# A change to a kernel

A Trainium2 kernel in raw Bass. Each change is traced through the code before it is run; then its result is given, and at the end why.

## The inputs

From the reference program:

~~~python
D_MODEL = 1024
BATCH = 1
SEQ = 512
DEPTH = 1
NSA_HEADS = 8
NSA_KV_HEADS = 2
NSA_HEAD_DIM = 64
NSA_GROUP = NSA_HEADS // NSA_KV_HEADS
NSA_WIDTH = NSA_HEADS * NSA_HEAD_DIM
CMP_BLOCK = 32
CMP_STRIDE = 16
SLC_BLOCK = 64
SLC_TOPK = 16
WINDOW = 512
Q_BLOCK = 128
FORCE_SCORE = 1e4
NEG_INF = -1e30
RWKV_HEADS = 8
RWKV_HEAD_DIM = 64
RWKV_WIDTH = RWKV_HEADS * RWKV_HEAD_DIM
DECAY_RANK = 64
ICLR_RANK = 64
VRES_RANK = 32
GATE_RANK = 128
LNX_EPS = 1e-5 * RWKV_HEAD_DIM
D_FF = 2816
CONV_WIDTH = 3
EPS = 1e-6
NSA_Q_COLS = NSA_WIDTH
NSA_KV_COLS = NSA_KV_HEADS * NSA_HEAD_DIM
NSA_GATE_COLS = NSA_HEADS * 3
RWKV_SPLITS = (RWKV_WIDTH, RWKV_WIDTH, RWKV_WIDTH, DECAY_RANK, ICLR_RANK, GATE_RANK)
RWKV_COLS = sum(RWKV_SPLITS)
MERGE_COLS = 2 * D_MODEL
IN_SPLITS = (NSA_Q_COLS, NSA_KV_COLS, NSA_KV_COLS, NSA_KV_COLS, NSA_KV_COLS, NSA_KV_COLS, NSA_KV_COLS, NSA_GATE_COLS, RWKV_COLS, MERGE_COLS)
IN_COLS = sum(IN_SPLITS)
DEPTH_2 = 2
N_MIXERS = 4
N_MOD = 9
def setup_inputs(seed=0):
    out = dict(first_inputs(seed))
    for name, value in second_inputs(seed + 1).items():
        if name != "x":
            out[name + "_2"] = value
    return out
def setup_inputs(seed=0):
    import zlib
    import numpy as np
    out = dict(_drawn_inputs(seed))
    spreads = {}
    factors = {'qk_gain': 5.349,
     'cmp_pe': 4.624,
     'rwkv_k_k': 5.445,
     'rwkv_ln_b': 8.0,
     'diff_lambda_2': 3.183,
     'diff_subln_g_2': 3.251}
    for name, (base, spread) in spreads.items():
        noise = np.random.default_rng([zlib.crc32(name.encode()), seed]).standard_normal(out[name].shape)
        drawn = base * np.exp(spread * noise) if base else spread * noise
        out[name] = __import__('jax').numpy.asarray(drawn.astype(out[name].dtype))
    for name, factor in factors.items():
        out[name] = (out[name] * factor).astype(out[name].dtype)
    return out
~~~

## The kernel

This version passes the check below. Parts that the changes do not touch are left out, as marked.

~~~python
from contextlib import ExitStack
import numpy as np
import concourse.bass as bass
from concourse import mybir
F32 = mybir.dt.float32
F32R = mybir.dt.float32r
I32 = mybir.dt.int32
ALU = mybir.AluOpType
ACT = mybir.ActivationFunctionType
AX = mybir.AxisListType
P = 128
S = 512
TT = S // P
D = 1024
KD = D // P
FF = 2816
KF = FF // P
# ... lines 18 to 23 stand in the diff
MOD_TILES = 72
# ... lines 25 to 93 left out
ROOTS = ((0, 5), (5, 8))
# ... lines 95 to 98 left out
PT_N = PT_STEP * (TT - 1) + S
class Segment:
    def __init__(self, name, first, tile, shapes, tiles):
        self.name, self.first, self.tile, self.shapes, self.tiles = name, first, tile, shapes, tiles
def plan_stream(first_block, second_block):
    up, down = [(KD, P)] * (2 * KF), [(n, P) for _, n in DOWN] * KD
# ... lines 105 to 115 left out
    for name, shapes, tiles in order:
# ... lines 117 to 119 left out
def build(nc, A, out, first_block=True, second_block=True):
    seg = plan_stream(first_block, second_block)
    units = [(s, n) for s in seg.values() for n in range(len(s.shapes))]
    with ExitStack() as ctx:
        def sb(name, shape, dt=F32, on=ctx):
            return on.enter_context(nc.sbuf_tensor(name, shape, dt))
        def sem(name):
            return ctx.enter_context(nc.semaphore(name))
# ... lines 128 to 131 left out
        xT = sb("xT", [P, KD, S])
        h_hi = sb("h_hi", [P, KD, S], F32R)
        h_lo = sb("h_lo", [P, KD, S], F32R)
        stage = sb("stage", [P, NSTAGE, SLOT])
        w_hi = sb("w_hi", [P, 2, SLOT], F32R)
        w_lo = sb("w_lo", [P, 2, SLOT], F32R)
# ... lines 138 to 142 left out
        if second_block:
            modv = sb("modv", [P, 2, 72])
            c_act = sb("c_act", [P, D])
# ... lines 146 to 151 stand in the diff
            lam_exp = sb("lam_exp", [P, 2])
            neg_lam = sb("neg_lam", [P, 1])
# ... lines 154 to 158 left out
        ident, means = cst[:, 0:128], cst[:, 128:256]
        pair_ones = cst[:, 256:384]
        def v(name, n=0, count=1):
            return vec[:, VEC[name][0] + n:VEC[name][0] + n + count]
        psum = ctx.enter_context(nc.psum_tensor("psum", [P, 8, S], F32))
# ... lines 164 to 170 left out
        lo_done = sem("lo_done")
        unit_done = sem("unit_done")
        x_ready = sem("x_ready")
        sq_done = sem("sq_done")
        ssq_done = sem("ssq_done")
        acc_done = sem("acc_done")
        std_done = sem("std_done")
# ... lines 178 to 183 stand in the diff
        hlo_pool = sem("hlo_pool")
        shifted = sem("shifted")
        silu_done = sem("silu_done")
        hid_done = sem("hid_done")
# ... lines 188 to 194 left out
        mod_vec = sem("mod_vec")
# ... lines 196 to 199 left out
        raw_done = sem("raw_done")
# ... lines 201 to 301 left out
        sq_sum = rexp[:, 1].rearrange("p t n -> p (t n)")
        x_tok, = phase(("x_tok", [P, TT, D], F32))
        _, hid_hi, hid_lo, s_buf, hid, taps = phase(
            ("apart_ffn", [P, APART], F32), ("hid_hi", [P, KF, S], F32R), ("hid_lo", [P, KF, S], F32R),
            ("s_buf", [P, 2, S], F32), ("hid", [P, 2, S], F32), ("taps", [P, 2, S], F32))
        z_tok, band = phase(("z_tok", [P, TT, D], F32), ("band", [P, 3, 4, P + 16], F32))
        qk_hi, qk_lo, v_tok, PT, es, ovar, raw_v = phase(
            ("qk_hi", [P, 2 * KD, S], F32R), ("qk_lo", [P, 2 * KD, S], F32R), ("v_tok", [P, TT, D], F32),
            ("PT", [P, 2, TT, S], F32), ("es", [P, DIFF_HEADS * TT, 2], F32), ("ovar", [P, DIFF_HEADS * TT], F32),
            ("raw_v", [P, 2, S], F32))
        rope, raw, turned_raw = PT[:, 0, 0:2], PT[:, 1, 0:2], PT[:, 1, 2:4]
# ... lines 313 to 326 left out
        def shape_of(c):
            s, n = units[c]
            return s.shapes[n]
        def slot(buf, c, kt, cols, ring):
            return buf[:, c % ring, 0:kt * cols].rearrange("p (k n) -> p k n", k=kt)
        def bank(c):
            return psum[:, c % 4, :]
        def sq(n_norm, k):
            return norm_t[:, k % 2]
        def z_bank(half, tt):
# ... lines 337 to 352 stand in the diff
        last_norm = 8
        if not second_block:
            NORM[8] = 2
        def source(c, i=0):
            s, n = units[c]
            kt, cols = s.shapes[n]
# ... lines 359 to 424 left out
        def _(pool):
# ... lines 426 to 433 left out
            def mod_loads(start, end):
                for t in range(start, min(end, 2 * MOD_TILES)):
                    mod_load(t, t % 2)
            def mod_loop(start, end):
                with pool.Fori(start // 2, end // 2) as i:
                    for e in range(2):
                        mod_load(2 * i + e, e)
# ... lines 441 to 459 left out
            for p in range(PAIRS):
# ... lines 461 to 481 left out
                if p == 0:
                    pool.memset(MR[:], 0.0).then_inc(rw_zero, 1)
# ... lines 484 to 507 stand in the diff
                gather_all(n_norm)
                low_parts(n_norm)
            pool.wait_ge(unit_done, seg["qkv"].first)
# ... lines 511 to 527 left out
        def _(act):
            def hi(c, i=0):
                c, i = fixed(c, i)
                if c >= NU:
                    return
                kt, cols = shape_of(c)
                act.wait_ge(loaded[c % NSTAGE], 16 * (c // NSTAGE + 1 + i))
                if not (isinstance(i, int) and c < 2):
                    act.wait_ge(unit_done, c + 4 * i - 1)
                act.activation(w_hi[:, c % 2, 0:kt * cols], stage[:, c % NSTAGE, 0:kt * cols],
                               ACT.Copy).then_inc(hi_done, 1)
# ... lines 539 to 552 left out
            def root(n_norm):
# ... lines 554 to 557 left out
                act.wait_ge(ssq_done, sums_before(n_norm + 1))
                act.activation(std[:], psum[:, 4, 0:TT], ACT.Sqrt, bias=eps[:, 0:1]).then_inc(std_done, 1)
# ... lines 560 to 571 stand in the diff
                        act.wait_ge(shifted, shifts[0])
                        act.activation(h_hi[:, k], turn_t[k % 4], ACT.Copy).then_inc(hhi_done, 1)
                    else:
                        act.activation(h_hi[:, k], turn_t[k % 4], ACT.Identity, bias=shift(k)).then_inc(hhi_done, 1)
            def up(f):
                s, pairs = seg[f"up{f}"], PAIR[f]
# ... lines 578 to 587 stand in the diff
                        hi(s.first + 2 * q + 3, i)
                        act.wait_ge(hid_done, p + 1)
# ... lines 590 to 593 left out
            def down(f, n_norm):
                s = seg[f"down{f}"]
                for n in range(KD):
                    if n == 1:
                        warm(ACT.Sqrt)
# ... lines 599 to 604 stand in the diff
                    if n == 0:
# ... lines 606 to 611 stand in the diff
                act.wait_ge(x_in[t], 16)
                if t >= 2:
                    act.wait_ge(sq_done, 2 * t - 2)
                junk = (norm_t[:] if t % 2 else rexp[:].rearrange("p a t n -> p a (t n)")).rearrange("p a n -> p (a n)")
                act.activation(junk, x_tok[:, t], ACT.Square, accum_out=ostd[:, t:t + 1]).then_inc(sq_done, 2)
            def plain(name):
                return lambda k: v(name, k)
            if first_block:
# ... lines 620 to 842 left out
                for n in range(KD):
                    for j in range(4):
                        act.wait_ge(unit_done, s.first + 4 * n + j + 1)
                        if j < 2:
                            if n >= 1:
                                act.wait_ge(y_step, 3 * n - (1 if j == 0 else 0))
                            act.activation(sg[:, j], bank(s.tile + 4 * n + j), ACT.Sigmoid).then_inc(sig_done, 1)
                        hi(s.first + 4 * n + j + 2)
                    act.wait_ge(y_step, 3 * n + 3)
# ... lines 852 to 858 stand in the diff
                def shift(layer, which):
                    return lambda k: modv[:, layer, 24 * which + k:24 * which + k + 1]
# ... lines 861 to 868 stand in the diff
                s = seg["pool"]
                round_h(3, shift(0, 1), {6: (s.first + 2,)})
                hi(s.first + 3)
                for half in range(2):
                    act.wait_ge(unit_done, s.first + 2 * half + 2)
                    for tt in (0, 2):
                        act.activation(z_tok[:, tt, half * S:half * S + S], psum[:, z_bank(half, tt), :],
                                       ACT.Copy).then_inc(z_act, 1)
                    hi(s.first + 4 + half)
# ... lines 878 to 894 stand in the diff
                    act.activation(qk_hi[:, m], norm_t[:, m % 2], ACT.Copy).then_inc(qkhi_done, 1)
                def take_v(h):
                    act.wait_ge(post_done, h + 1)
# ... lines 898 to 904 stand in the diff
                def square_o(h):
# ... lines 906 to 942 left out
                for step, h in (("sq", 6), ("root", 0), ("sq", 7), ("hi", 0), ("hi", 1), ("root", 1), ("hi", 2), ("hi", 3),
                                ("hi", 4), ("hi", 5), ("hi", 6), ("hi", 7)):
# ... lines 945 to 951 stand in the diff
            for k in range(KD):
# ... lines 953 to 956 left out
        def _(dve):
            def lo(c, i=0):
                c, i = fixed(c, i)
                if c >= NU:
                    return
                kt, cols = shape_of(c)
# ... lines 963 to 971 stand in the diff
                dve.wait_ge(rbc_done, NORM[n_norm] + 1)
            def norm(n_norm, scale, shift, also={}):
                base = KD * NORM[n_norm]
                spread(n_norm)
                for k in range(KD + 1):
                    if NORM[n_norm] == 0 and k == 2:
                        lo(1)
                    if k < KD:
                        if k >= 4:
                            h_lo_ready(dve, n_norm, k - 4)
                        for c in also.get(k, ()):
                            lo(c)
                        dve.scalar_tensor_tensor(out=turn_t[k % 4], in0=xT[:, k], scalar=scale(k),
                                                 in1=psum[:, 5, :], op0=ALU.mult, op1=ALU.mult).then_inc(t_done, 1)
                    if k % 2:
                        dve.wait_ge(hhi_done, base + k)
# ... lines 988 to 993 stand in the diff
                dve.wait_ge(mod_in[t % 2], 16 * (t // 2 + 1) + 32 * i)
                if isinstance(i, int):
                    dst = modv[:].rearrange("p a b -> p (a b)")[:, t + 4 * i:t + 4 * i + 1]
                else:
                    dst = mod_four[:, (t - MOD_AT["up1"]) % 4:(t - MOD_AT["up1"]) % 4 + 1]
                dve.tensor_tensor_reduce(out=mod_w[:, t % 2], in0=mod_w[:, t % 2], in1=c_act[:], scale=1.0, scalar=0.0,
                                         op0=ALU.mult, op1=ALU.add,
                                         accum_out=dst).then_inc(mod_done, 1)
            def mod_vectors(layer):
                dve.wait_ge(mod_done, MOD_TILES * (layer + 1))
                dve.tensor_tensor(modv[:, layer], modv[:, layer], v("mod_b", MOD_TILES * layer, MOD_TILES),
                                  ALU.add).then_inc(mod_out, 1)
                dve.wait_ge(mod_out, layer + 1)
                for which in range(3):
# ... lines 1008 to 1013 stand in the diff
                        i = dve.tensor_scalar(gates[:, layer, which], cols[:, 16:24], 1.0 if which == 1 else 0.5,
                                              None, ALU.mult)
                i.then_inc(mod_vec, 1)
            def up(f):
                s, pairs = seg[f"up{f}"], PAIR[f]
                def tap(half, c, i):
# ... lines 1020 to 1027 stand in the diff
                                             in1=taps[:, half, 1:S], op0=ALU.mult, op1=ALU.add).then_inc(tap_done, 1)
                    dve.wait_ge(tap_done, base + 2)
                    dve.scalar_tensor_tensor(out=taps[:, half, 2:S], in0=src[:, 0:S - 2], scalar=col[:, 0:1],
                                             in1=taps[:, half, 2:S], op0=ALU.mult, op1=ALU.add).then_inc(tap_done, 1)
# ... lines 1032 to 1046 stand in the diff
                        dve.wait_ge(hidhi_done, p + 1)
# ... lines 1048 to 1055 left out
                        dve.tensor_copy(modv[:].rearrange("p a b -> p (a b)")[:, bass.ds(MOD_AT["up1"] + 4 * i, 4)],
                                        mod_four[:]).then_inc(mod_put, 1)
# ... lines 1058 to 1060 left out
            def add_to_x(s, n, last_unit, gate):
# ... lines 1062 to 1088 stand in the diff
            for tt in range(TT):
# ... lines 1090 to 1094 left out
            if first_block:
# ... lines 1096 to 1475 left out
                for n in range(KD):
                    for j in range(4):
# ... lines 1478 to 1484 left out
                        if j == 3:
                            dve.wait_ge(sig_done, 2 * n + 2)
                            dve.tensor_tensor(sg[:, 1], sg[:, 1], bank(s.tile + 4 * n + 3), ALU.mult).then_inc(y_step, 1)
# ... lines 1488 to 1508 stand in the diff
                    return lambda k: modv[:, layer, 24 * which + k:24 * which + k + 1]
# ... lines 1510 to 1518 stand in the diff
                for half in range(2):
                    dve.wait_ge(unit_done, s.first + 2 * half + 2)
                    for tt in (1, 3):
                        dve.tensor_copy(z_tok[:, tt, half * S:half * S + S], psum[:, z_bank(half, tt), :]).then_inc(z_dve, 1)
                    lo(s.first + 4 + half)
                for n in range(KD):
# ... lines 1525 to 1540 stand in the diff
                    dve.wait_ge(qkhi_done, m + 1)
                    dve.tensor_tensor(qk_lo[:, m], norm_t[:, m % 2], qk_hi[:, m].bitcast(F32),
# ... lines 1543 to 1556 left out
                def raw_of_v(h):
                    dve.wait_ge(unit_done, s.first + 2 * KD + h + 1)
# ... lines 1559 to 1570 stand in the diff
                        turn_qk(n - 1)
# ... lines 1572 to 1575 left out
                def var_o(h):
                    cols = slice(TT * h, TT * h + TT)
# ... lines 1578 to 1631 left out
                for step, h in (("var", 5), ("take", 6), ("rec", 0), ("take", 7), ("norm", 0), ("var", 6), ("norm", 1), ("low", 0),
# ... lines 1633 to 1642 stand in the diff
                if k >= 2:
                    dve.wait_ge(xt_done, k - 1)
                dve.scalar_tensor_tensor(out=y_out[:, k % 2], in0=xT[:, k], scalar=v("final_g", k),
# ... lines 1646 to 1652 stand in the diff
                wh, wl = slot(w_hi, c, kt, cols, 2), slot(w_lo, c, kt, cols, 2)
# ... lines 1654 to 1659 stand in the diff
                m.then_inc(unit_done, 1)
            def keep_busy(count):
# ... lines 1662 to 1668 stand in the diff
                                      start=start and tt == 0, stop=stop, skip_group_check=True)
# ... lines 1670 to 1682 left out
            def spread_rstd(n_norm):
                pe.wait_ge(rstd_done, NORM[n_norm] + 1)
                for tt in range(TT):
# ... lines 1686 to 1692 stand in the diff
                def body(i):
                    for j in range(4):
                        if not (isinstance(i, int) and i == 0):
# ... lines 1696 to 1706 stand in the diff
                    for e, at in ((0, k), (1, k - LAG)):
                        if not 0 <= at < KD:
# ... lines 1709 to 1720 left out
                        if at == KD - 1:
                            m.then_inc(unit_done, 1)
            def down(f, n_norm):
# ... lines 1724 to 1730 stand in the diff
                        pe.wait_ge(hidlo_done, pairs + k0 + kt)
                        product(s.first + 3 * n + j, 0, range(k0, k0 + kt), (hid_hi, hid_lo), s.tile + n, j == 0, j == 2)
                    if n >= 1:
                        sum_squares(n_norm, n - 1)
                sum_squares(n_norm, KD - 1)
            def mixed_out(name, n_norm, operands):
                s = seg[name]
                for n in range(KD):
                    if n >= 4:
                        pe.wait_ge(x_ready, KD * NORM[n_norm] + n - 3)
                    operands(n)
                    if n >= 1:
                        sum_squares(n_norm, n - 1)
                sum_squares(n_norm, KD - 1)
# ... lines 1745 to 1750 left out
            if first_block:
# ... lines 1752 to 2161 left out
                def y_unit(n):
                    if n == 0:
                        c = seg["mix_out"].first
                        pe.wait_ge(lo_done, c + 1)
                        wh, wl, dst = slot(w_hi, c, KD, P, 2), slot(w_lo, c, KD, P, 2), bank(seg["mix_out"].tile)
                        for k in range(KD):
# ... lines 2168 to 2170 left out
                            m = pe.matmul(dst, wl[:, k], y_hi[:, k], start=False, stop=k == KD - 1)
                        m.then_inc(unit_done, 1)
# ... lines 2173 to 2183 stand in the diff
                s = seg["pool"]
# ... lines 2185 to 2201 left out
                def pool_units(n):
# ... lines 2203 to 2207 left out
                    for tt in range(TT):
                        skip, end = (8 if tt == 0 else 0), (P + 8 if tt == TT - 1 else P + 16)
                        kind = 0 if tt == 0 else 2 if tt == TT - 1 else 1
                        last = pe.matmul(psum[:, (s.tile + n) % 4, tt * P - 8 + skip:tt * P - 8 + end],
                                         z_tok[:, tt, n * P:n * P + P], band[:, kind, n // 2, skip:end],
# ... lines 2213 to 2225 stand in the diff
                    if part == 0:
                        pe.wait_ge(lo_done, c + 1)
                        if h >= 1:
                            pe.wait_ge(raw_done, 2 * KD + h)
                    wh, wl = slot(w_hi, c, KD, P, 2), slot(w_lo, c, KD, P, 2)
# ... lines 2231 to 2243 left out
                for n in range(2 * KD):
# ... lines 2245 to 2253 stand in the diff
                def score(m):
                    h, cols = m // 4, slice(m % 4 * P, m % 4 * P + P)
# ... lines 2256 to 2332 left out
                for step, h in (("sum", 6), ("spread", 0), ("spread", 1), ("sum", 7), ("out", 0), ("spread", 2), ("out", 1),
                                ("spread", 3), ("out", 2), ("spread", 4), ("out", 3), ("spread", 5), ("out", 4),
                                ("spread", 6), ("out", 5), ("spread", 7), ("out", 6), ("out", 7)):
                    {"sum": sum_o, "spread": spread_o, "out": first_out}[step](h)
                def out_unit(n):
# ... lines 2338 to 2344 stand in the diff
            base = KD * NORM[last_norm]
# ... lines 2346 to 2374 left out
    for kind, tt in enumerate((0, 1, TT - 1)):
        s = tt * P + np.arange(P)[:, None]
        cols = tt * P - 8 + np.arange(P + 16)[None, :]
# ... lines 2378 to 2406 left out
    qkv = units_of(x["diff_w_qkv_2"], KD)
# ... lines 2408 to 2436 left out
    pairs = [(s // 2 == t // 2) & (s < t)] + [(s // (2 * b) == t // (2 * b)) & (s // b > t // b) for b in (2, 4, 8, 16, 32)]
# ... lines 2438 to 2440 left out
def kernel(**inputs):
# ... lines 2442 to 2445 left out
    A = {n: nc.dram_tensor(f"in_{n}", a.shape, mybir.dt.from_np(a.dtype), kind="ExternalInput").ap()
# ... lines 2447 to 2451 left out
~~~

## The check

Each version is built for the chip and then run in the instruction-level simulator with its race detector on. The run must end, and the outputs must be finite and agree with the reference within bounds. A version can fail by a data race, a semaphore race, a deadlock, NaN or inf, wrong values, a read of memory that it has not written, or a refusal by the build. The simulator fills memory that was never written with NaN and refuses most reads of bytes that still belong to an earlier tile.

## Change 1, to the kernel above

~~~diff
--- before.py
+++ after.py
@@ -18,6 +18,8 @@
 DOWN = [(0, 8), (8, 7), (15, 7)]
 SLOT = KD * P
 LAG = 3
+EARLY_LAG = 4
+EARLY = (1, 2, 4, 5, 6, 7)
 APART = 376
 NSTAGE = 4
 EPS = 1e-6
@@ -146,6 +148,8 @@
             mod_w = sb("mod_w", [P, 2, D])
             mod_four = sb("mod_four", [P, 4])
             scales = sb("scales", [P, 2, 3, KD])
+            shift_2 = sb("shift_2", [P, 2, 3, KD, 2], F32R)
+            shift_w = sb("shift_w", [P, 2])
             gates = sb("gates", [P, 2, 3, KD])
             lam_in = sb("lam_in", [P, 4 * HD])
             lam_sum = sb("lam_sum", [P, 2])
@@ -178,6 +182,9 @@
         warmed = sem("warmed")
         rstd_done = sem("rstd_done")
         rbc_done = sem("rbc_done")
+        uhi_done, ulo_done, u_used = sem("uhi_done"), sem("ulo_done"), sem("u_used")
+        shift_step = sem("shift_step")
+        early_step, early_copy = sem("early_step"), sem("early_copy")
         t_done = sem("t_done")
         hhi_done = sem("hhi_done")
         hlo_done = sem("hlo_done")
@@ -337,16 +344,30 @@
             return (6, 7, 4, 5)[tt] if half else tt
         UP_RUNS = {
             f: [(0, 1), (1, 9), (10, 1)] for f in range(5)}
-        MOD_AT = {"mix_in": 0, "merge": 25, "mix_out": 57, "down0": 64, "up1": 85, "down1": 129}
+        MOD_AT = {"mix_in": 0, "merge": 25, "mix_out": 65, "down0": 72, "up1": 93, "down1": 137}
         PAIR = {f: KF * (f - (0 if first_block else 1)) for f in range(5)}
         NORM = {n: n - (0 if first_block else 2) for n in range(9)}
         POOLED = [1, 2, 3, 4, 5, 6, 7, 8]
         ADDS = KD - 2
         def sums_before(n_norm):
             return sum(1 if n in POOLED else KD for n in range(1, n_norm))
+        UP_NORM = (1, 2, 4, 5, 7)
         turn_t = [norm_t[:, 0], norm_t[:, 1]] + [rexp[:, n].rearrange("p t n -> p (t n)") for n in range(2)]
         def h_lo_ready(eng, n_norm, k):
             eng.wait_ge(hlo_pool if k % 2 else hlo_done, (KD // 2) * n_norm + k // 2 + 1)
+        rbc = hid[:, 1]
+        SCALE = {1: [v("norm_ffn", k) for k in range(KD)]}
+        SHIFT = {}
+        if second_block:
+            for n, (layer, which) in {2: (0, 0), 4: (0, 2), 5: (1, 0), 6: (1, 1), 7: (1, 2)}.items():
+                SCALE[n] = [scales[:, layer, which, k:k + 1] for k in range(KD)]
+                SHIFT[n] = shift_2[:, layer, which]
+        def early_of(n_norm):
+            return (qk_hi[:, 0:KD], qk_lo[:, 0:KD]) if n_norm == 7 else (h_hi, h_lo)
+        def early_before(n_norm):
+            return EARLY.index(n_norm)
+        def steps_before(n_norm):
+            return sum(2 if n == 1 else 3 for n in EARLY[:EARLY.index(n_norm)])
         def adds_before(n_norm):
             return ADDS * POOLED.index(n_norm)
         ffns = ([0] if first_block else []) + ([1, 2, 3, 4] if second_block else [])
@@ -484,24 +505,24 @@
                     pool.memset(Sh[:, 0], 0.0).then_inc(rw_zero, 1)
                     pool.memset(Ap[:], 0.0).then_inc(rw_zero, 1)
             mod_loads(26, 28)
-            mod_loop(28, 58)
-            mod_loads(58, 59)
+            mod_loop(28, 66)
+            mod_loads(66, 67)
             for n in range(KD):
                 if n < KD - 1:
-                    mod_loads(59 + n, 60 + n)
+                    mod_loads(67 + n, 68 + n)
                 gather(1, n)
             low_parts(1)
             for n in range(KD):
                 if n < KD - 1:
-                    mod_loads(66 + 3 * n, 69 + 3 * n)
+                    mod_loads(74 + 3 * n, 77 + 3 * n)
                 gather(2, n)
             low_parts(2)
-            mod_loads(87, 88)
-            mod_loop(88, 130)
-            mod_loads(130, 131)
+            mod_loads(95, 96)
+            mod_loop(96, 138)
+            mod_loads(138, 139)
             for n in range(KD):
                 if n < KD - 1:
-                    mod_loads(131 + 3 * n, 134 + 3 * n)
+                    mod_loads(139 + 3 * n, 142 + 3 * n)
                 gather(3, n)
             low_parts(3)
             for n_norm in (4, 5, 6):
@@ -560,12 +581,23 @@
                 if n_norm in (1, 2, 4, 5, 7):
                     warm(ACT.Silu)
             shifts = [0]
-            def round_h(n_norm, shift, also={}):
+            def early_hi(n_norm, k):
+                if n_norm not in EARLY:
+                    return
+                if n_norm > 1 and k == 0:
+                    act.wait_ge(mod_vec, 1 if n_norm < 5 else 2)
+                act.wait_ge(x_ready, KD * NORM[n_norm] + k + 1)
+                act.activation(early_of(n_norm)[0][:, k], xT[:, k], ACT.Copy, scale=SCALE[n_norm][k]).then_inc(uhi_done, 1)
+            def round_h(n_norm, shift, also={}, first=0):
                 for k in range(KD):
                     for c in also.get(k, ()):
                         hi(c)
                     at = KD * NORM[n_norm] + k
                     act.wait_ge(t_done, at + 1)
+                    if n_norm in EARLY and k < KD - 1:
+                        act.wait_ge(u_used, (KD - 1) * early_before(n_norm) + k + 1)
+                    elif n_norm in EARLY:
+                        act.wait_ge(unit_done, first + 2)
                     if k % 2 and n_norm > 1:
                         act.activation(turn_t[k % 4], turn_t[k % 4], ACT.Identity, bias=shift(k)).then_inc(shifted, 1)
                         shifts[0] += 1
@@ -578,10 +610,15 @@
                 def body(i):
                     for q in range(2):
                         p = pairs + 2 * i + q
-                        hi(s.first + 2 * q + 2, i)
+                        early = isinstance(i, int) and i == 0 and q == 0
+                        if not early:
+                            hi(s.first + 2 * q + 2, i)
                         if f == 0:
                             act.wait_ge(tap_done, 6 * (2 * i + q) + 3)
                             act.activation(s_buf[:, q], taps[:, 0], ACT.Silu).then_inc(silu_done, 1)
+                        elif early:
+                            act.wait_ge(early_step, steps_before(UP_NORM[f]) + 2)
+                            act.activation(s_buf[:, q], taps[:, 0], ACT.Silu, bias=shift_w[:, 0:1]).then_inc(silu_done, 1)
                         else:
                             act.wait_ge(unit_done, s.first + 4 * i + 2 * q + 1)
                             act.activation(s_buf[:, q], bank(s.tile + 2 * q), ACT.Silu).then_inc(silu_done, 1)
@@ -599,6 +636,7 @@
                     for j in range(3):
                         hi(s.first + 3 * n + j + 2)
                     square(n_norm, n)
+                    early_hi(n_norm, n)
             def mixed_out(name, n_norm, tiles=range(KD)):
                 s = seg[name]
                 for n in tiles:
@@ -606,6 +644,7 @@
                         warm(ACT.Sqrt)
                     hi(s.first + n + 2)
                     square(n_norm, n)
+                    early_hi(n_norm, n)
             act.wait_ge(filled, 2)
             warm(ACT.Sqrt)
             for t in range(TT):
@@ -852,7 +891,7 @@
                     act.activation(y_hi[:, n], y_t, ACT.Copy).then_inc(yhi_done, 1)
                 mixed_out("mix_out", 1)
                 root(1)
-                round_h(1, zero_shift)
+                round_h(1, zero_shift, {4: (seg["up0"].first + 2,)}, seg["up0"].first)
                 up(0)
                 down(0, 2 if second_block else 8)
             if second_block:
@@ -861,8 +900,7 @@
                 root(2)
                 if not first_block:
                     hi(1)
-                act.wait_ge(mod_vec, 1)
-                round_h(2, shift(0, 0))
+                round_h(2, shift(0, 0), {4: (seg["up1"].first + 2,)}, seg["up1"].first)
                 up(1)
                 down(1, 3)
                 root(3)
@@ -878,17 +916,17 @@
                 warm(ACT.Sqrt)
                 for n in range(KD):
                     square(4, n)
+                    early_hi(4, n)
                 root(4)
-                round_h(4, shift(0, 2))
+                round_h(4, shift(0, 2), {4: (seg["up2"].first + 2,)}, seg["up2"].first)
                 up(2)
                 down(2, 5)
                 root(5)
-                act.wait_ge(mod_vec, 2)
-                round_h(5, shift(1, 0))
+                round_h(5, shift(1, 0), {4: (seg["up3"].first + 2,)}, seg["up3"].first)
                 up(3)
                 down(3, 6)
                 root(6)
-                round_h(6, shift(1, 1))
+                round_h(6, shift(1, 1), {4: (seg["qkv"].first + 2,)}, seg["qkv"].first)
                 s = seg["qkv"]
                 def qk_round(m):
                     act.wait_ge(roped, 3 * (m + 1))
@@ -898,7 +936,8 @@
                     act.activation(v_tok[:, :, h * P:(h + 1) * P],
                                    psum[:, 4, :].rearrange("p (t n) -> p t n", t=TT), ACT.Copy).then_inc(vtok_done, 1)
                 for n in range(2 * KD):
-                    hi(s.first + n + 2)
+                    if n >= 1:
+                        hi(s.first + n + 2)
                     if n >= 2:
                         qk_round(n - 2)
                 qk_round(2 * KD - 2)
@@ -945,7 +984,7 @@
                     {"sq": square_o, "hi": round_o, "root": root_o}[step](h)
                 mixed_out("attn_out", 7)
                 root(7)
-                round_h(7, shift(1, 2))
+                round_h(7, shift(1, 2), {4: (seg["up4"].first + 2,)}, seg["up4"].first)
                 up(4)
                 down(4, 8)
             root(last_norm)
@@ -963,9 +1002,26 @@
                 dve.wait_ge(hi_done, c + 4 * i + 1)
                 dve.tensor_tensor(w_lo[:, c % 2, 0:kt * cols], stage[:, c % NSTAGE, 0:kt * cols],
                                   w_hi[:, c % 2, 0:kt * cols].bitcast(F32), ALU.subtract).then_inc(lo_done, 1)
+            def early_lo(n_norm, k):
+                if n_norm not in EARLY:
+                    return
+                dve.wait_ge(uhi_done, KD * early_before(n_norm) + k + 1)
+                hi, low = early_of(n_norm)
+                dve.scalar_tensor_tensor(out=low[:, k], in0=xT[:, k], scalar=SCALE[n_norm][k],
+                                         in1=hi[:, k].bitcast(F32), op0=ALU.mult, op1=ALU.subtract).then_inc(ulo_done, 1)
+            def early_products(n_norm, first, tile, dst):
+                if n_norm > 1:
+                    dve.wait_ge(unit_done, first + 2)
+                    dve.tensor_reduce(shift_w[:], psum[:, 6, 0:4].rearrange("p (e n) -> p e n", e=2), AX.X,
+                                      ALU.add).then_inc(early_step, 1)
+                for e in range(2):
+                    dve.wait_ge(unit_done, first + e + 1)
+                    last = dve.tensor_tensor(dst[e], bank(tile + e), bc_of[n_norm], ALU.mult).then_inc(early_step, 1)
+            bc_of = {n: raw_v[:, 0] if n == 6 else rbc for n in EARLY}
             def spread(n_norm):
                 dve.wait_ge(std_done, NORM[n_norm] + 1)
                 dve.reciprocal(rstd[:], std[:]).then_inc(rstd_done, 1)
+                early_lo(n_norm, KD - 1)
                 if NORM[n_norm] == 0:
                     lo(0)
                     dve.wait_ge(x_ready, KD)
@@ -988,6 +1044,9 @@
                         dve.scalar_tensor_tensor(out=h_lo[:, k - 1], in0=turn_t[(k - 1) % 4], scalar=shift(k - 1),
                                                  in1=h_hi[:, k - 1].bitcast(F32), op0=ALU.add,
                                                  op1=ALU.subtract).then_inc(hlo_done, 1)
+                if n_norm in EARLY:
+                    dve.tensor_copy(bc_of[n_norm], psum[:, 5, :]).then_inc(early_copy, 1)
+                    dve.wait_ge(early_copy, early_before(n_norm) + 1)
             def mod(t, i=0):
                 if not second_block or isinstance(i, int) and t + 4 * i >= 2 * MOD_TILES:
                     return
@@ -1008,6 +1067,10 @@
                     cols = modv[:, layer, 24 * which:24 * which + 24]
                     dve.scalar_tensor_tensor(out=scales[:, layer, which], in0=cols[:, 8:16], scalar=1.0,
                                              in1=v("norm_g", 8 * (3 * layer + which), 8), op0=ALU.add, op1=ALU.mult)
+                    dve.tensor_copy(shift_2[:, layer, which, :, 0], cols[:, 0:8]).then_inc(shift_step, 1)
+                    dve.wait_ge(shift_step, 3 * layer + which + 1)
+                    dve.tensor_tensor(shift_2[:, layer, which, :, 1], cols[:, 0:8],
+                                      shift_2[:, layer, which, :, 0].bitcast(F32), ALU.subtract)
                     if which == 1 and layer == 0:
                         i = dve.tensor_tensor(gates[:, layer, which], cols[:, 16:24], v("pool_scale", 0, 8), ALU.mult)
                     else:
@@ -1020,8 +1083,12 @@
                     u = c - s.first
                     col = vec[:, bass.ds(VEC["conv"][0] + 3 * (u + 4 * i), 3)]
                     base = 3 * (u + 4 * i)
-                    dve.wait_ge(unit_done, c + 4 * i + 1)
-                    src = bank(s.tile + u)
+                    early = isinstance(i, int) and i == 0 and u < 2
+                    if early:
+                        dve.wait_ge(early_step, u + 1)
+                    else:
+                        dve.wait_ge(unit_done, c + 4 * i + 1)
+                    src = (s_buf[:, 1], hid[:, 0])[u] if early else bank(s.tile + u)
                     dve.tensor_scalar(taps[:, half], src, col[:, 2:3], None, ALU.mult).then_inc(tap_done, 1)
                     dve.wait_ge(tap_done, base + 1)
                     dve.scalar_tensor_tensor(out=taps[:, half, 1:S], in0=src[:, 0:S - 1], scalar=col[:, 1:2],
@@ -1032,15 +1099,25 @@
                 def body(i):
                     for q in range(2):
                         p, c = pairs + 2 * i + q, s.first + 2 * q
-                        lo(c + 2, i)
+                        early = isinstance(i, int) and i == 0 and q == 0
+                        if early:
+                            early_products(UP_NORM[f], s.first, s.tile,
+                                           (s_buf[:, 1], hid[:, 0]) if f == 0 else (taps[:, 0], taps[:, 1]))
+                        else:
+                            lo(c + 2, i)
                         if f == 0:
                             tap(0, c, i)
                             tap(1, c + 1, i)
                             dve.wait_ge(tap_done, 6 * (2 * i + q) + 6)
                         dve.wait_ge(silu_done, p + 1)
                         dve.wait_ge(unit_done, c + 4 * i + 2)
-                        dve.tensor_tensor(hid[:, q], s_buf[:, q], taps[:, 1] if f == 0 else bank(s.tile + 2 * q + 1),
-                                          ALU.mult).then_inc(hid_done, 1)
+                        if early and f:
+                            dve.wait_ge(early_step, steps_before(UP_NORM[f]) + 3)
+                            dve.scalar_tensor_tensor(out=hid[:, q], in0=taps[:, 1], scalar=shift_w[:, 1:2], in1=s_buf[:, q],
+                                                     op0=ALU.add, op1=ALU.mult).then_inc(hid_done, 1)
+                        else:
+                            dve.tensor_tensor(hid[:, q], s_buf[:, q], taps[:, 1] if f == 0 else bank(s.tile + 2 * q + 1),
+                                              ALU.mult).then_inc(hid_done, 1)
                         if f == 1:
                             mod(MOD_AT["up1"] + 2 * q, i)
                         lo(c + 3, i)
@@ -1062,27 +1139,32 @@
                 dve.wait_ge(unit_done, last_unit + 1)
                 dve.scalar_tensor_tensor(out=xT[:, n], in0=bank(s.tile + n), scalar=gate(n), in1=xT[:, n],
                                          op0=ALU.mult, op1=ALU.add).then_inc(x_ready, 1)
-            def down(f, gate):
+            def down(f, gate, n_norm):
                 s = seg[f"down{f}"]
                 for n in range(KD):
                     for j in range(3):
                         if n == KD - 1 and j == 2:
                             add_to_x(s, n, s.first + 3 * n + 2, gate)
                         lo(s.first + 3 * n + j + 2)
+                        if n >= 1 and j == 0:
+                            early_lo(n_norm, n - 1)
                         if s.name in MOD_AT and n < KD - 1:
                             mod(MOD_AT[s.name] + 3 * n + j)
                     if n < KD - 1:
                         add_to_x(s, n, s.first + 3 * n + 2, gate)
-            def mixed_out(name, gate, tiles=range(KD)):
+            def mixed_out(name, gate, n_norm, tiles=range(KD)):
                 s = seg[name]
                 for n in tiles:
                     if n < KD - 1:
                         lo(s.first + n + 2)
+                        if n >= 1:
+                            early_lo(n_norm, n - 1)
                         if s.name in MOD_AT:
                             mod(MOD_AT[s.name] + n)
                     add_to_x(s, n, s.first + n, gate)
                     if n == KD - 1:
                         lo(s.first + n + 2)
+                        early_lo(n_norm, n - 1)
             one = lambda n: 1.0
             def plain(name):
                 return lambda k: v(name, k)
@@ -1488,21 +1570,23 @@
                             dve.wait_ge(y_step, 3 * n + 2)
                             dve.tensor_tensor(y_t, y_t, sg[:, 1], ALU.add).then_inc(y_step, 1)
                         lo(u + 2)
-                        mod(MOD_AT["merge"] + 4 * n + j)
+                        mod(MOD_AT["merge"] + 5 * n + j)
+                        if j == 3:
+                            mod(MOD_AT["merge"] + 5 * n + 4)
                     dve.wait_ge(yhi_done, n + 1)
                     dve.tensor_tensor(y_lo[:, n], y_t, y_hi[:, n].bitcast(F32), ALU.subtract).then_inc(ylo_done, 1)
-                mixed_out("mix_out", one)
-                norm(1, plain("norm_ffn"), zero_shift)
+                mixed_out("mix_out", one, 1)
+                norm(1, plain("norm_ffn"), zero_shift, {5: (seg["up0"].first + 2,)})
                 up(0)
-                down(0, one)
+                if second_block:
+                    mod_vectors(0)
+                down(0, one, 2)
             if second_block:
                 if not first_block:
                     for t in range(2 * MOD_TILES):
                         mod(t)
                     mod_vectors(0)
                     mod_vectors(1)
-                else:
-                    mod_vectors(0)
                 def scale(layer, which):
                     return lambda k: scales[:, layer, which, k:k + 1]
                 def shift(layer, which):
@@ -1510,9 +1594,9 @@
                 def gate(layer, which):
                     return lambda k: gates[:, layer, which, k:k + 1]
                 dve.wait_ge(mod_vec, 1)
-                norm(2, scale(0, 0), shift(0, 0))
+                norm(2, scale(0, 0), shift(0, 0), {5: (seg["up1"].first + 2,)})
                 up(1)
-                down(1, gate(0, 0))
+                down(1, gate(0, 0), 3)
                 s = seg["pool"]
                 norm(3, scale(0, 1), shift(0, 1), {7: (s.first + 2,)})
                 lo(s.first + 3)
@@ -1525,16 +1609,18 @@
                     dve.wait_ge(pool_y, n + 1)
                     dve.scalar_tensor_tensor(out=xT[:, n], in0=bank(s.tile + n), scalar=gate(0, 1)(n), in1=xT[:, n],
                                              op0=ALU.mult, op1=ALU.add).then_inc(x_ready, 1)
-                norm(4, scale(0, 2), shift(0, 2))
+                    if n >= 1:
+                        early_lo(4, n - 1)
+                norm(4, scale(0, 2), shift(0, 2), {5: (seg["up2"].first + 2,)})
                 up(2)
-                down(2, gate(0, 2))
                 if first_block:
                     mod_vectors(1)
                 dve.wait_ge(mod_vec, 2)
-                norm(5, scale(1, 0), shift(1, 0))
+                down(2, gate(0, 2), 5)
+                norm(5, scale(1, 0), shift(1, 0), {5: (seg["up3"].first + 2,)})
                 up(3)
-                down(3, gate(1, 0))
-                norm(6, scale(1, 1), shift(1, 1))
+                down(3, gate(1, 0), 6)
+                norm(6, scale(1, 1), shift(1, 1), {5: (seg["qkv"].first + 2,)})
                 s = seg["qkv"]
                 dve.wait_ge(tables, 48)
                 def qk_low(m):
@@ -1559,12 +1645,17 @@
                     if h >= 2:
                         dve.wait_ge(post_done, h - 1)
                     dve.tensor_copy(raw_v[:, h % 2], psum[:, 5, :]).then_inc(raw_done, 1)
+                early_products(6, s.first, s.tile, (raw[:, 0], raw[:, 1]))
+                for n in range(2):
+                    dve.wait_ge(early_step, steps_before(6) + 2 + n)
+                    dve.tensor_scalar(raw[:, n], raw[:, n], shift_w[:, n:n + 1], None, ALU.add).then_inc(raw_done, 1)
                 for n in range(2 * KD):
                     dve.wait_ge(unit_done, s.first + n + 1)
                     if n >= 2:
                         dve.wait_ge(roped, 3 * (n - 1))
-                    dve.tensor_copy(raw[:, n % 2], bank(s.tile + n)).then_inc(raw_done, 1)
-                    lo(s.first + n + 2)
+                        dve.tensor_copy(raw[:, n % 2], bank(s.tile + n)).then_inc(raw_done, 1)
+                    if n >= 1:
+                        lo(s.first + n + 2)
                     if n >= 2:
                         qk_low(n - 2)
                     if n >= 1:
@@ -1633,10 +1724,10 @@
                                 ("var", 7), ("norm", 2), ("rec", 1), ("norm", 3), ("low", 2), ("norm", 4), ("low", 4),
                                 ("norm", 5), ("norm", 6), ("low", 6), ("norm", 7)):
                     {"take": take_o, "rec": rec_o, "norm": norm_o, "var": var_o, "low": low_o}[step](h)
-                mixed_out("attn_out", gate(1, 1))
-                norm(7, scale(1, 2), shift(1, 2))
+                mixed_out("attn_out", gate(1, 1), 7)
+                norm(7, scale(1, 2), shift(1, 2), {5: (seg["up4"].first + 2,)})
                 up(4)
-                down(4, gate(1, 2))
+                down(4, gate(1, 2), 8)
             n_norm = last_norm
             spread(n_norm)
             for k in range(KD):
@@ -1646,7 +1737,7 @@
                                          in1=psum[:, 5, :], op0=ALU.mult, op1=ALU.mult).then_inc(t_done, 1)
         @block.tensor
         def _(pe):
-            def product(c, i, k_tiles, acts, tile, start, stop):
+            def product(c, i, k_tiles, acts, tile, start, stop, n_norm=None):
                 c, i = fixed(c, i)
                 kt, cols = shape_of(c)
                 pe.wait_ge(lo_done, c + 4 * i + 1)
@@ -1654,6 +1745,9 @@
                 a_hi, a_lo = acts
                 dst = bank(tile)[0:cols, :]
                 for n, k in enumerate(k_tiles):
+                    if n_norm is not None:
+                        pe.wait_ge(hhi_done, KD * NORM[n_norm] + k + 1)
+                        h_lo_ready(pe, n_norm, k)
                     pe.matmul(dst, wh[:, n], a_hi[:, k], start=start and n == 0, stop=False)
                     pe.matmul(dst, wh[:, n], a_lo[:, k], start=False, stop=False)
                     m = pe.matmul(dst, wl[:, n], a_hi[:, k], start=False, stop=stop and n == kt - 1)
@@ -1662,7 +1756,20 @@
                 for cols in count:
                     for at in range(0, cols, 256):
                         pe.matmul(psum[:, 7, at:at + 256], ident, cst[:, 0:256], start=True, stop=True)
+            def sum_early(n_norm, last):
+                src = sq(n_norm, KD - 1) if last else sq_sum
+                if last:
+                    pe.wait_ge(sq_done, KD * NORM[n_norm] + KD)
+                else:
+                    pe.wait_ge(acc_done, adds_before(n_norm) + ADDS)
+                for tt in range(TT):
+                    m = pe.matmul(psum[:, 4, tt:tt + 1], src[:, tt * P:(tt + 1) * P], means[:, 0:1],
+                                  start=not last and tt == 0, stop=last, skip_group_check=True)
+                if last:
+                    m.then_inc(ssq_done, 1)
             def sum_squares(n_norm, k):
+                if n_norm in EARLY:
+                    return
                 def over_tokens(src, start, stop):
                     for tt in range(TT):
                         m = pe.matmul(psum[:, 4, tt:tt + 1], src[:, tt * P:(tt + 1) * P], means[:, 0:1],
@@ -1686,7 +1793,7 @@
                     m = pe.matmul(psum[:, 5, tt * P:(tt + 1) * P], rstd[:, tt:tt + 1].to_broadcast([P, P]), ident,
                                   start=True, stop=True)
                 m.then_inc(rbc_done, 1)
-                if n_norm in POOLED:
+                if n_norm in POOLED and n_norm not in EARLY:
                     keep_busy([512, 512])
             def up(f, n_norm):
                 s, pairs = seg[f"up{f}"], PAIR[f]
@@ -1696,11 +1803,48 @@
                             pe.wait_ge(hid_done, pairs + 2 * i - 1 + j // 2)
                         if isinstance(i, int) and i == 0 and j < 2:
                             if j == 0:
-                                first_units(s, n_norm)
+                                early_units(s, n_norm)
                         else:
-                            product(s.first + j, i, range(KD), (h_hi, h_lo), s.tile + j, True, True)
+                            product(s.first + j, i, range(KD), (h_hi, h_lo), s.tile + j, True, True,
+                                    n_norm if isinstance(i, int) and i == 0 and j == 2 else None)
                 for start, count in UP_RUNS[f]:
                     repeat(pe, start, count, body)
+            def early_units(s, n_norm):
+                kt, cols = shape_of(s.first)
+                pe.wait_ge(x_ready, KD * NORM[n_norm] + 6)
+                if n_norm > 1:
+                    pe.wait_ge(mod_vec, 1 if n_norm < 5 else 2)
+                at_tile = KD * early_before(n_norm)
+                hi, low = early_of(n_norm)
+                for step in range(KD + EARLY_LAG):
+                    for e, at in ((0, step), (1, step - EARLY_LAG)):
+                        if not 0 <= at < KD:
+                            continue
+                        c = s.first + e
+                        if at == 0:
+                            pe.wait_ge(lo_done, c + 1)
+                        if e == 0:
+                            pe.wait_ge(uhi_done, at_tile + at + 1)
+                        wh, wl, dst = slot(w_hi, c, kt, cols, 2), slot(w_lo, c, kt, cols, 2), bank(s.tile + e)
+                        if e == 0:
+                            pe.wait_ge(ulo_done, at_tile + at + 1)
+                        if n_norm > 1:
+                            shift_dst = psum[:, 6, 2 * e:2 * e + 2]
+                            pe.matmul(shift_dst, wh[:, at], SHIFT[n_norm][:, at], start=e == 0 and at == 0, stop=False,
+                                      skip_group_check=True)
+                            pe.matmul(shift_dst, wl[:, at], SHIFT[n_norm][:, at], start=False, stop=e == 1 and at == KD - 1,
+                                      skip_group_check=True)
+                        pe.matmul(dst, wh[:, at], hi[:, at], start=at == 0, stop=False)
+                        pe.matmul(dst, wl[:, at], hi[:, at], start=False, stop=False)
+                        m = pe.matmul(dst, wh[:, at], low[:, at], start=False, stop=at == KD - 1)
+                        if at == KD - 1:
+                            m.then_inc(unit_done, 1)
+                        elif e == 1:
+                            m.then_inc(u_used, 1)
+                    if step in (0, 2):
+                        sum_early(n_norm, step == 2)
+                    if step == 4:
+                        spread_rstd(n_norm)
             def first_units(s, n_norm):
                 kt, cols = shape_of(s.first)
                 for k in range(KD + LAG):
@@ -1724,7 +1868,7 @@
                 s, pairs = seg[f"down{f}"], PAIR[f]
                 for n in range(KD):
                     if n < 4:
-                        pe.wait_ge(hid_done, pairs + KF)
+                        pe.wait_ge(hid_done, pairs + KF - 1 + n // 2)
                     else:
                         pe.wait_ge(x_ready, KD * NORM[n_norm] + n - 3)
                     for j, (k0, kt) in enumerate(DOWN):
@@ -2173,11 +2317,9 @@
                         return
                     product(seg["mix_out"].first + n, 0, range(KD), (y_hi, y_lo), seg["mix_out"].tile + n, True, True)
                 mixed_out("mix_out", 1, y_unit)
-                spread_rstd(1)
                 up(0, 1)
                 down(0, 2 if second_block else 8)
             if second_block:
-                spread_rstd(2)
                 up(1, 2)
                 down(1, 3)
                 spread_rstd(3)
@@ -2213,13 +2355,10 @@
                                          start=tt == 0, stop=tt == TT - 1, skip_group_check=True)
                     last.then_inc(pool_y, 1)
                 mixed_out("pool", 4, pool_units)
-                spread_rstd(4)
                 up(2, 4)
                 down(2, 5)
-                spread_rstd(5)
                 up(3, 5)
                 down(3, 6)
-                spread_rstd(6)
                 s = seg["qkv"]
                 def v_part(h, part):
                     c = s.first + 2 * KD + h
@@ -2245,9 +2384,9 @@
                     if n >= 4:
                         pe.wait_ge(raw_done, n - 3)
                     if n == 0:
-                        first_units(s, 6)
+                        early_units(s, 6)
                     elif n >= 2:
-                        product(s.first + n, 0, range(KD), (h_hi, h_lo), s.tile + n, True, True)
+                        product(s.first + n, 0, range(KD), (h_hi, h_lo), s.tile + n, True, True, 6 if n == 2 else None)
                 for part in range(4):
                     v_part(0, part)
                 M = 4 * DIFF_HEADS
@@ -2338,7 +2477,6 @@
                     if n >= 2:
                         product(seg["attn_out"].first + n, 0, range(KD), (h_hi, h_lo), seg["attn_out"].tile + n, True, True)
                 mixed_out("attn_out", 7, out_unit)
-                spread_rstd(7)
                 up(4, 7)
                 down(4, 8)
             spread_rstd(last_norm)
~~~

### Trace

1. Hunks in order.
- Constants `EARLY_LAG = 4`, `EARLY = (1, 2, 4, 5, 6, 7)`.
- SBUF `shift_2` (F32R, 384 bytes a partition) and `shift_w` (8 bytes); six new semaphores.
- `MOD_AT` renumbered; `rbc = hid[:, 1]`; tables SCALE, SHIFT; helpers for operands and counts.
- Pool: `mod_loads` and `mod_loop` ranges renumbered.
- ACT: `early_hi` writes h_hi (qk_hi for norm 7); `round_h` waits on `u_used`; the up body takes its first pair from `taps`; `hi(first+2)` moves into `round_h`.
- DVE: `early_lo`, `early_products`, copy of bank 5, shift split, `mod_vectors` moved earlier, qkv units 0 and 1 replaced.
- PE: `sum_early`, `early_units` (banks 1, 2, 4, 5, 6), waits in `product`, weaker `hid_done` wait in down, `spread_rstd` moved.

2. Algebra. The old h is x·rstd·scale + shift. The early product is W·(x·scale), multiplied by `bc_of`, plus W·shift. For a SwiGLU pair, `bias=shift_w[:, 0:1]` and `scalar=shift_w[:, 1:2]` add the shift. Norm 1 has `zero_shift`, and the rstd factor is per token, so it is applied before the taps. qkv adds it with `tensor_scalar`. The values agree.

3. Shift columns. `start=e == 0 and at == 0` clears bank 6 once. Unit 1 first writes columns 2:4 at step 4 with start False. Their bits are clear, so the first matmul overwrites and the rest add, as the Trainium skill's PSUM page states. wh and wl each multiply both halves, and the reduce over n sums the two columns: W·shift. All of it precedes `unit_done` first+2, which DVE awaits before the reduce. For norms 2, 4 and 5, later bank 6 writes sit behind x_ready of the next norm, which DVE increments after that reduce.

4. Does anything overwrite `shift_2` or read it early? Its first half is awaited through `shift_step` 3·layer+which+1 (1..6). The second half precedes the gates instruction carrying `mod_vec`, and PE waits `mod_vec` 1 or 2. ACT waits the same before it reads `scales`. DVE reads `scales` in down0 before its own `mod_vec` wait, but `early_lo` waits `uhi_done`, which ACT raises only after `mod_vec`; that closes it.

5. Is `mod_vec` reachable? `mod_vectors(0)` now needs mod_done 72 before down0. Merge makes 25 + 8·5 = 65, mix_out adds 7: 72. Down0 covers 72..92, up1 93..136 (11·4), down1 137..143 with the guard. `mod_vectors(1)` runs before down2: 144. Pool loads run 66, then 67+n, 74+3n, 95, loop 96..137, 138, 139+3n. Each lies two ahead of the DVE index: load 67+n needs mod 65+n, done at mix_out n before its add. Load 76 needs mod 74, done in down0 n=0. Loop bounds are even. The gather of tile n follows that load, so no cycle arises from it.

6. ACT against DVE in down. DVE at n, j=0 does `lo(first+3n+2)` and then `early_lo(n-1)`. ACT's order is the hi up to 3n+1, square n-1, early_hi n-1, then hi 3n+2. Square and early_hi need x_ready of tile n-1, issued at the end of DVE's trip n-1. Trip 7 has the add at j=2, then lo; tile 7's low part comes in `spread`, after `std_done`. There `ssq_done` comes from PE step 2, which needs ulo only to tile 2. No cycle.

7. PE `early_units`: steps 0..11. Step 0 sums acc tiles, step 2 tile 7, step 4 spreads rstd. Steps 5..7 need ulo 6..8; the eighth stands after `rstd_done` on DVE and waits only uhi 8. Unit first ends at step 7, unit first+1 at step 11. `u_used` rises seven times a norm, matching `(KD - 1) * early_before + k + 1`; tile 7 uses `unit_done` first+2.

8. `hi(first+2)` at k=4 waits unit_done first+1, met at step 7 and independent of the norm. DVE's lo comes at k=5, after the fifth t. Of DVE's t steps ACT needs only t_done 4 before that hi. No deadlock. The up body skips both for i=0, q=0; qkv skips n=0. Each weight unit is rounded once.

9. h_hi overwritten under PE? Early copies are read last by unit 1's `wh·low`, whose increment is `u_used`; ACT awaits it before writing tile k. DVE and Pool write h_lo behind hhi_done. For norm 7 attn_out still reads h_hi, and the early copies go to qk_hi and qk_lo, whose score reads come before attn_out on PE. Early writes for norms 2, 4, 5, 6 follow x_ready, hence the last readers.

10. Aliases. Float offsets: s_buf 22904, hid 23928, taps 24952, end 25976; qk phase PT 20480, raw 22528..23552, raw_v 24672. Norm 6 writes raw_v[:, 0] while down3 still owns hid_lo (to 22904): disjoint. raw overlaps the last hid_lo tile, but its write waits unit_done first+2, after down3. Norm 7's rbc at 24440 falls on PT, es, ovar and raw_v, whose users precede attn_out. hid_hi[0] at 376 overlaps qk_hi, but it comes after hid_done, which needs both early units. Norm 1's earlier neighbours are in left-out lines.

11. FFN 0: early products write s_buf[:, 1] and hid[:, 0]; taps wait `early_step` 1 and 2. ACT rewrites s_buf[:, 1] only at tap_done 9. hid[:, 0] is rewritten by DVE itself after tap_done 6. `rbc` in hid[:, 1] is read before q=1 writes it. For other FFNs the steps are shift 1, gate 2, value 3, as the waits `+ 2` and `+ 3` expect; steps_before is 0, 2, 5, 8, 11, 14.

12. PSUM banks. Units 0 and 1 reuse the banks of tiles 4 and 5, and x_ready 6 covers them. Down's new wait gives pairs+21 for n=0, 1, whose banks held pair 20, and pairs+22 for n=2, 3. Bank 4: `start` only at tt=0 of the sum, then tile 7 adds onto set bits. `ssq_done` rises once a norm. keep_busy is dropped for the early norms, with no wait on it shown.

13. Operands. `early_products` takes one PSUM tensor and an SBUF copy, one being the limit on VectorE. ACT's scale is a [P, 1] pointer, which the ScalarE page allows. The float32r matmul has two moving columns, and the Trainium skill states no minimum. The two new tensors hold 392 bytes; the total cannot be formed from the printed lines.

14. Weighing. No count disagrees, and no wait lacks its increment. The riskiest new access is ACT's overwrite of h_hi under the early units, closed by `act.wait_ge(u_used, (KD - 1) * early_before(n_norm) + k + 1)`. Remaining doubt is the unseen aliases of norm 1, the SBUF total and the two-column matmul. The forecast is that this version will pass.

Verdict before the run: it passes the check (chance of passing: 77 in 100).

### Result

The version passed the check. It also gave the right result on a Trainium2 chip.

## Why change 1 passed

A near version failed with a data race:

~~~text
RaceCondition: Single-core race (core 0)
WRITE(h_hi) without proper synchronization with prior op READ(h_hi) which is PE instruction #11806, but this WRITE is only synchronized with PE instructions through #11800.
Prior Instruction I-17779 :  PE Matmult out=[dt.float32@psum_set+1536:[[4096, 128], [1, 512]]] in=[dt.float32r@h_hi_set:[[4096, 128], [1, 512]], dt.float32r@w_lo_set+1024:[[2048, 128], [1, 128]]] start_tensor_calc=False stop_tensor_calc=False tile_size=(128, 128) tile_position=(0, 0) 
[cut]
~~~

From that version to this one:

~~~diff
--- before.py
+++ after.py
@@ -363,4 +363,6 @@
                 SCALE[n] = [scales[:, layer, which, k:k + 1] for k in range(KD)]
                 SHIFT[n] = shift_2[:, layer, which]
+        def early_of(n_norm):
+            return (qk_hi[:, 0:KD], qk_lo[:, 0:KD]) if n_norm == 7 else (h_hi, h_lo)
         def early_before(n_norm):
             return EARLY.index(n_norm)
@@ -586,5 +588,5 @@
                     act.wait_ge(mod_vec, 1 if n_norm < 5 else 2)
                 act.wait_ge(x_ready, KD * NORM[n_norm] + k + 1)
-                act.activation(h_hi[:, k], xT[:, k], ACT.Copy, scale=SCALE[n_norm][k]).then_inc(uhi_done, 1)
+                act.activation(early_of(n_norm)[0][:, k], xT[:, k], ACT.Copy, scale=SCALE[n_norm][k]).then_inc(uhi_done, 1)
             def round_h(n_norm, shift, also={}, first=0):
                 for k in range(KD):
@@ -1005,6 +1007,7 @@
                     return
                 dve.wait_ge(uhi_done, KD * early_before(n_norm) + k + 1)
-                dve.scalar_tensor_tensor(out=h_lo[:, k], in0=xT[:, k], scalar=SCALE[n_norm][k],
-                                         in1=h_hi[:, k].bitcast(F32), op0=ALU.mult, op1=ALU.subtract).then_inc(ulo_done, 1)
+                hi, low = early_of(n_norm)
+                dve.scalar_tensor_tensor(out=low[:, k], in0=xT[:, k], scalar=SCALE[n_norm][k],
+                                         in1=hi[:, k].bitcast(F32), op0=ALU.mult, op1=ALU.subtract).then_inc(ulo_done, 1)
             def early_products(n_norm, first, tile, dst):
                 if n_norm > 1:
@@ -1813,4 +1816,5 @@
                     pe.wait_ge(mod_vec, 1 if n_norm < 5 else 2)
                 at_tile = KD * early_before(n_norm)
+                hi, low = early_of(n_norm)
                 for step in range(KD + EARLY_LAG):
                     for e, at in ((0, step), (1, step - EARLY_LAG)):
@@ -1831,7 +1835,7 @@
                             pe.matmul(shift_dst, wl[:, at], SHIFT[n_norm][:, at], start=False, stop=e == 1 and at == KD - 1,
                                       skip_group_check=True)
-                        pe.matmul(dst, wh[:, at], h_hi[:, at], start=at == 0, stop=False)
-                        pe.matmul(dst, wl[:, at], h_hi[:, at], start=False, stop=False)
-                        m = pe.matmul(dst, wh[:, at], h_lo[:, at], start=False, stop=at == KD - 1)
+                        pe.matmul(dst, wh[:, at], hi[:, at], start=at == 0, stop=False)
+                        pe.matmul(dst, wl[:, at], hi[:, at], start=False, stop=False)
+                        m = pe.matmul(dst, wh[:, at], low[:, at], start=False, stop=at == KD - 1)
                         if at == KD - 1:
                             m.then_inc(unit_done, 1)
~~~

The easiest place to break is norm 7. `early_hi(7, k)` runs inside `mixed_out("attn_out", 7)` with `act.wait_ge(x_ready, KD * NORM[n_norm] + k + 1)` as its only wait on the progress of attn_out. That shows tile k finished, while PE still has later attn_out units to run, each with `product(..., range(KD), (h_hi, h_lo), ...)` over all eight tiles. For the other early norms the closing segment reads other operands: `hid_hi`, `hid_lo` in down, `y_hi`, `y_lo` in mix_out, `z_tok` and `band` in pool.

`early_of` keeps it right by sending norm 7 to `qk_hi[:, 0:KD]` and `qk_lo[:, 0:KD]`. `early_hi`, `early_lo` and `early_units` all use that pair.

The near version wrote `h_hi[:, k]` for every early norm. Its message gives WRITE(h_hi) against PE instruction #11806, with synchronisation only through #11800. The printed read is tile 0 of `h_hi` with `w_lo`, output at psum+1536, which is bank 3. The message does not name the segment or the writer, but the only `h_hi` write that the repair moves is `early_hi` for norm 7, so the read belongs to a later attn_out unit.

The deciding rule, from the message, is that a write must be synchronised with every earlier read of those bytes. The code shows that x_ready for tile k does not give that. `round_h(7)` rewrites `h_hi` safely, since its t_done follows all eight x_ready.

The trace in hindsight. Step 9 decided it: "For norm 7 attn_out still reads h_hi, and the early copies go to qk_hi and qk_lo". Step 14 put a different overwrite first, the one held by `u_used`. Two wordings are false. Step 8 calls step 7 "independent of the norm": PE reaches it only past `spread_rstd` at step 4, which waits `rstd_done` of that norm, so it is independent only of the t loop. Step 10 has norm 6 write `raw_v[:, 0]` while down3 still owns `hid_lo`: that copy stands at the end of `norm(6, ...)`, after every down3 unit. Both conclusions stand. Recounted and agreeing: mod_done 72 before down0, `steps_before` 0, 2, 5, 8, 11, 14, and down's waits at pairs+21 and pairs+22. Step 10's offsets rested on left-out lines: the body of `phase`. The pass in the check settles the SBUF total and norm 1's aliases there; the right result on the chip also covers the two-column float32r matmul.

To carry over. When a change writes a matmul operand buffer before its old phase has ended, list the units of that phase still reading the whole buffer; a per-tile ready count for the output does not release the input.
